# A change to a kernel

A Trainium2 kernel in raw Bass. Each change is traced through the code before it is run; then its result is given, and at the end why.

## The inputs

From the reference program:

~~~python
D_MODEL = 1024
BATCH = 1
SEQ = 512
DEPTH = 1
DEC_BATCH = 1
DEC_SEQ = 64
PAST_LEN = 128
CHUNK = 64
H_M = 4
HD_M = 128
D_M = H_M * HD_M
CONV_W = 4
H_FOX = 8
HD_FOX = 64
D_FOX = H_FOX * HD_FOX
FOX_BLOCK = 128
H_MEM = 4
HD_MEM = 128
D_MEM = H_MEM * HD_MEM
N_MEM = 256
N_BRANCH = 3
SPLIT_SIZES = (D_M, D_M, D_M, D_M, H_M, H_M, D_FOX, D_FOX, D_FOX, H_FOX, D_MEM, N_BRANCH * D_MODEL)
N_IN = 4 * D_M + 2 * H_M + 3 * D_FOX + H_FOX + D_MEM + N_BRANCH * D_MODEL
PEER_HEADS = 8
PEER_DQ = 256
N_KEYS = 128
N_EXPERTS = N_KEYS * N_KEYS
PEER_TOPK = 16
PEER_BLOCK = 256
EPS = 1e-6
kernel_name = 'hybrid_mlstm_fox_peer_stream'
~~~

The reference program's inputs, by name, type and shape:

~~~text
x_prompt: float32 [1, 512, 1024]
x_sample: float32 [1, 64, 1024]
mem_prompt: float32 [1, 256, 1024]
cache_fox_k: float32 [1, 1, 128, 8, 64]
cache_fox_v: float32 [1, 1, 128, 8, 64]
cache_fox_lf: float32 [1, 1, 128, 8]
state_mlstm_c: float32 [1, 1, 4, 128, 128]
state_mlstm_n: float32 [1, 1, 4, 128]
state_mlstm_m: float32 [1, 1, 4]
state_conv: float32 [1, 1, 3, 1024]
cache_mem_k: float32 [1, 1, 256, 4, 128]
cache_mem_v: float32 [1, 1, 256, 4, 128]
norm_mix: float32 [1, 1024]
w_in: float32 [1, 1024, 7184]
conv_w: float32 [1, 4, 1024]
conv_b: float32 [1, 1024]
b_m_i: float32 [1, 4]
b_m_f: float32 [1, 4]
norm_m_head: float32 [1, 512]
b_fox_f: float32 [1, 8]
norm_mem: float32 [1, 1024]
w_mem_kv: float32 [1, 1024, 1024]
w_up_m: float32 [1, 512, 1024]
w_up_f: float32 [1, 512, 1024]
w_up_c: float32 [1, 512, 1024]
w_out: float32 [1, 1024, 1024]
norm_ffn: float32 [1, 1024]
peer_wq: float32 [1, 1024, 2048]
peer_keys: float32 [1, 8, 2, 128, 128]
peer_u: float32 [1, 16384, 1024]
peer_v: float32 [1, 16384, 1024]
norm_final: float32 [1024]
~~~

## The kernel

This version passes the check below. Parts that the changes do not touch are left out, as marked.

~~~python
from contextlib import ExitStack
import concourse.bass as bass
from concourse import mybir
F32 = mybir.dt.float32
BF16 = mybir.dt.bfloat16
U32 = mybir.dt.uint32
ALU = mybir.AluOpType
ACT = mybir.ActivationFunctionType
AX = mybir.AxisListType
P = 128
D = 1024
KT = D // P
TP, TS = 512, 64
T = TP + TS
HALF = T // 2
NTT = 5
NMEM = 256
# ... lines 18 to 23 left out
NKEY = 128
# ... lines 25 to 30 left out
N_T, N_SMALL, N_MEMK, N_MEMV, N_MV, N_FV = 8, 1, 4, 4, 4, 4
U_T = 0
# ... lines 33 to 45 left out
RAW, RING = 4, 8
MQ, MK, FQ, FK, CQ, MO = 0, 4, 8, 12, 16, 20
# ... lines 48 to 53 left out
C_MIX, C_FFN, C_FIN, C_MEM, C_HEAD, C_CW, C_CB, C_ZB, C_IB = 0, 8, 16, 24, 32, 36, 68, 76, 77
N_PAR = 78
NSP = P
TD = T - NSP
NST = TOPK * NPH
RG = 6
NFT = 4
HP = P // 2
# ... lines 62 to 129 left out
def program(nc, a, o):
    ctx = ExitStack()
    with ctx:
        BASE = (nc.sbuf_base + 63) // 64 * 64
        used = [BASE]
        def place(name, offset, shape, dt):
            return nc.alloc_sbuf_tensor_at(name, shape, dt, offset=offset)
        def sb(name, shape, dt):
            size = 2 if dt == BF16 else 4
            n = size
            for x in shape[1:]:
                n *= x
            t = place(name, used[0], shape, dt)
            used[0] += (n + 31) // 32 * 32
            return t
        def sem(name):
            return ctx.enter_context(nc.semaphore(name))
        ps = ctx.enter_context(nc.psum_tensor("ps", [P, 8, 512], F32))
        xT = sb("xT", [P, KT, T], F32)
        act_hi = sb("act_hi", [P, KT, T], BF16)
        act_lo = sb("act_lo", [P, KT, T], BF16)
        raw = sb("raw", [P, RAW, 1024], F32)
        w_hi = sb("w_hi", [P, RING, 1024], BF16)
        w_lo = sb("w_lo", [P, RING, 1024], BF16)
        par = sb("par", [P, N_PAR], F32)
        ones = sb("ones", [P, P], F32)
        ident = sb("ident", [P, P], F32)
        causal = sb("causal", [P, P], F32)
        identb = sb("identb", [P, P], BF16)
        maskneg = sb("maskneg", [P, P], BF16)
        iota = sb("iota", [P, P], F32)
# ... lines 161 to 166 stand in the diff
        mix_sq = place("mix_sq", ARENA, [P, KT, T], F32)
        mem_x = place("mem_x", ARENA + 8 * T * 4, [P, KT, NMEM], F32)
        mem_sq = place("mem_sq", ARENA + 8 * T * 4 + 8192, [P, KT, NMEM], F32)
        mem_h = place("mem_h", ARENA + 8 * T * 4 + 8192, [P, KT, NMEM], F32)
        mix_h = place("mix_h", ARENA + 8 * T * 4 + 16384, [P, KT, T], F32)
        used[0] = ARENA + 24 * T * 4
        V0 = used[0]
        mv = sb("mv", [P, NTT, 512], F32)
        fv = sb("fv", [P, NTT, 512], F32)
        qz = place("qz", V0, [P, 2, 2, T], F32)
        mg_hi = place("mg_hi", V0, [P, KT, T], BF16)
# ... lines 178 to 183 stand in the diff
        vc = sb("vc", [P, 2, 512], F32)
        kpast = sb("kpast", [P, HF // 2, PAST], F32)
        vpast = sb("vpast", [P, 512], F32)
        W0 = used[0]
        wk = sb("wk", [P, 5, T], F32)
        R0 = used[0]
        lsig = sb("lsig", [40, T], F32)
        m_row = sb("m_row", [4, T], F32)
        nM = sb("nM", [4, T], F32)
        cum = sb("cum", [P, 704], F32)
        c_row = sb("c_row", [4, T], F32)
        cum3 = place("cum3", used[0] - T * 4, [P, 704], BF16)
        pick3 = sb("pick3", [P, HF], BF16)
        cS = sb("cS", [P, NTT, HM], F32)
        stage = place("stage", R0, [P, 2, T], F32)
        zrow = place("zrow", W0, [40, T], F32)
        trow = place("trow", W0 + 2304, [40, T], F32)
# ... lines 201 to 207 left out
        xs = place("xs", W0 + 2 * T * 4, [P, KT, 3 + TS], F32)
        assert used[0] <= nc.sbuf_usable_end, used[0] - nc.sbuf_usable_end
        GSB = P * TBLK * 4
        qr = place("qr", ARENA, [P, 2, T], F32)
# ... lines 212 to 220 left out
        keys = place("keys", used[0], [P, NHC, NKEY], F32)
        eq3 = place("eq3", used[0], [P, 2, TOPK, HP], BF16)
# ... lines 223 to 225 left out
        gsb = place("gsb", ARENA, [P, 2, P, TBLK], F32)
# ... lines 227 to 261 left out
        fin_y = place("fin_y", ARENA, [P, KT, T], F32)
        fin_sq = place("fin_sq", ARENA + GSB, [P, KT, T], F32)
        fin_r = place("fin_r", ARENA + GSB + KT * T * 4, [P, T], F32)
# ... lines 265 to 273 left out
        raw_loaded = [sem(f"raw_loaded{i}") for i in range(RAW)]
        hi_ready, lo_ready, unit_used = sem("hi_ready"), sem("lo_ready"), sem("unit_used")
        mem_in, x_in, par_in, small_in, cw_in = sem("mem_in"), [sem("x_in0"), sem("x_in1")], sem("par_in"), sem("small_in"), sem("cw_in")
        keys_in = sem("keys_in")
        consts, filled = sem("consts"), sem("filled")
        n_sq, n_add, n_ssq, n_rms, n_inv = sem("n_sq"), sem("n_add"), sem("n_ssq"), sem("n_rms"), sem("n_inv")
        n_scaled, n_hi, n_lo = sem("n_scaled"), sem("n_hi"), sem("n_lo")
        t_evac, nat_evac, memk_evac = sem("t_evac"), sem("nat_evac"), sem("memk_evac")
        row_dve, row_act, c_turned, cS_ready = sem("row_dve"), sem("row_act"), sem("c_turned"), sem("cS_ready")
        xs_ready, conv_step, conv_y, conv_done = sem("xs_ready"), sem("conv_step"), sem("conv_y"), sem("conv_done")
        early_out, late_out, conv_out, state_out = sem("early_out"), sem("late_out"), sem("conv_out"), sem("state_out")
        m_bn, m_bc, m_s, m_arg, m_exp, m_mask = sem("m_bn"), sem("m_bc"), sem("m_s"), sem("m_arg"), sem("m_exp"), sem("m_mask")
        m_sw, m_acc, m_act, m_dve, m_ssq = sem("m_sw"), sem("m_acc"), sem("m_act"), sem("m_dve"), sem("m_ssq")
        m_kt, m_st = sem("m_kt"), sem("m_st")
        nb_sq, nb_hi, nb_dve, mo_sig = sem("nb_sq"), sem("nb_hi"), sem("nb_dve"), sem("mo_sig")
        q_apart, cum_zero, cum_split = sem("q_apart"), sem("cum_zero"), sem("cum_split")
        a_sc, a_max, a_neg, a_exp = sem("a_sc"), sem("a_max"), sem("a_neg"), sem("a_exp")
        a_rcp, a_norm, a_tr, a_pt = sem("a_rcp"), sem("a_norm"), sem("a_tr"), sem("a_pt")
        a_pv, a_oh, a_ol = sem("a_pv"), sem("a_oh"), sem("a_ol")
        g_ready, g_sig, g_prod, g_acc, g_mhi, g_mlo = (
            sem("g_ready"), sem("g_sig"), sem("g_prod"), sem("g_acc"), sem("g_mhi"), sem("g_mlo"))
        fill_half, fill_evac = sem("fill_half"), sem("fill_evac")
        gate_out = [sem("gate_out0"), sem("gate_out1")]
        gate_in = [sem(f"gate_in{i}") for i in range(GATE_SLOTS)]
        x2_ready = sem("x2_ready")
        q_evac, s_ready, tk1 = sem("q_evac"), sem("s_ready"), sem("tk1")
        tk, tk_exp, tk_turned, soft, paired = sem("tk"), sem("tk_exp"), sem("tk_turned"), sem("soft"), sem("paired")
        b_col, b_hot, b_prod, b_evac, b_written = (
            sem("b_col"), sem("b_hot"), sem("b_prod"), sem("b_evac"), [sem("b_written0"), sem("b_written1")])
        h_written = [sem("h_written0"), sem("h_written1")]
        gh_in = [sem("gh_in0"), sem("gh_in1")]
        gelu_done, w_mul, w_hi_done, w_lo_done = sem("gelu_done"), sem("w_mul"), sem("w_hi_done"), sem("w_lo_done")
        v_ready, acc_done = sem("v_ready"), sem("acc_done")
        half_kept, tok_turned, rows_known = sem("half_kept"), sem("tok_turned"), sem("rows_known")
# ... lines 308 to 313 stand in the diff
        @block.sync
        def _(sp):
            def load(src, slot, first, need):
# ... lines 317 to 324 stand in the diff
                    load(a["units"][i * RAW + k], k, False, i * RAW + k - RAW + 1)
            for n in range(U_PEER // RAW * RAW, U_PEER):
                load(a["units"][n], n % RAW, False, n - RAW + 1)
            with sp.Fori(0, NCH // RAW) as i:
                for k in range(RAW):
                    load(a["u_units"][i * RAW + k], (U_PEER + k) % RAW, False, i * RAW + (U_PEER + k - RAW + 1))
            for k in range(GRP):
                load(a["v_units"][k], (U_V + k) % RAW, False, U_V + k - RAW + 1)
            def load_gh(g, pg, need):
                if need is not None:
                    sp.wait_ge(w_mul, need)
                sp.dma_start(Gb[pg][:, :, :, :].rearrange("e b c t -> e b (c t)"),
                             gd[:, :, bass.ds(g * GRP, GRP), :].rearrange("b e c t -> e b (c t)")).then_inc(gh_in[pg], 16)
                sp.dma_start(Hb[pg][:, :, :], hd[bass.ds(g * GRP, GRP)].rearrange("c e t -> e c t")).then_inc(gh_in[pg], 16)
            def load_group(g, pg):
                load_gh(g, pg, (g - 1) * GRP)
                for k in range(GRP):
                    load(a["v_units"][g * GRP + k], (U_V + k) % RAW, False, g * GRP + (U_V + k - RAW + 1))
            for b in range(2):
                sp.wait_ge(b_written[b], NBLK // 2 * PIECES * 16)
            for b in range(2):
                sp.wait_ge(h_written[b], 8 * (NCH - 2 * GRP))
            load_gh(0, 0, None)
            for k in range(GRP, 2 * GRP):
                load(a["v_units"][k], (U_V + k) % RAW, False, U_V + k - RAW + 1)
            load_gh(1, 1, None)
            with sp.Fori(0, (NG - 4) // 2) as i:
                for b in range(2):
                    load_group(i * 2 + 2 + b, b)
            for b in range(2):
                sp.wait_ge(h_written[b], 8 * NCH)
            for g in range(NG - 2, NG):
                load_group(g, g % 2)
            for k in range(0, KT, 2):
                sp.wait_ge(n_scaled, 3 * KT + k + 2)
                sp.dma_start(o["y"][:, k:k + 2, :], fin_y[:, k:k + 2, :]).then_inc(y_out, 16)
            sp.wait_ge(y_out, KT // 2 * 16)
        @block.gpsimd
        def _(pool):
            pool.memset(ones[:, :], 1.0).then_inc(consts, 1)
            pool.memset(ident[:, :], 0.0).then_inc(filled, 1)
# ... lines 366 to 368 left out
            pool.memset(epsb[:, :], EPS).then_inc(consts, 1)
# ... lines 370 to 374 left out
            for m in (ident, identb):
# ... lines 376 to 381 left out
            def low_half(n, k):
                pool.wait_ge(hi_ready, n + 1)
                pool.tensor_tensor(w_lo[:, k % RING, :], raw[:, k % RAW, :], w_hi[:, k % RING, :],
                                   ALU.subtract).then_inc(lo_ready, 1)
# ... lines 386 to 398 left out
                low_half(U_PEER + m, U_PEER + m)
            for c in range(NCH):
                if c + RING < NCH:
                    low_half(U_PEER + RING + c, U_PEER + RING + c)
                for s in [s for s in range(NST) if row_chunk(s) == c]:
                    if s == 0:
                        pool.wait_ge(rows_known, 1)
                    fetch(s, a["u_rows"], (dot_done, s - RG + 1) if s >= RG else None)
            for s in range(NST):
                fetch(s, v_rows, (comb_done, s - RG + 1) if s >= RG else (dot_done, NST - (NST - 1 - s) % RG))
        @block.scalar
        def _(act):
# ... lines 411 to 417 stand in the diff
                act.dma_start(c0[:, :, :], a["c0"]).then_inc(small_in, 16)
                act.dma_start(n0[:, :], a["n0"]).then_inc(small_in, 16)
                act.dma_start(m0[:, :], a["m0"].rearrange("a h -> h a")).then_inc(small_in, 16)
                act.dma_start(m0b[:, :], a["m0"].broadcast_to((P, HM))).then_inc(small_in, 16)
                act.dma_start(kc[:, :, :], a["kc"]).then_inc(small_in, 16)
                act.dma_start(vc[:, :, :], a["vc"]).then_inc(small_in, 16)
                act.dma_start(kpast[:, :, :], a["kpast"]).then_inc(small_in, 16)
                act.dma_start(vpast[:, :], a["vpast"]).then_inc(small_in, 16)
            def square(x, sq, ready=None, tiles=range(KT)):
                for k in tiles:
                    if ready:
                        act.wait_ge(*ready(k))
                    act.activation(sq[:, k, :], x[:, k, :], ACT.Square).then_inc(n_sq, 1)
            def root(i, out, sums):
                act.activation(warm[:, i:i + 1], epsb[:, 0:1], ACT.Sqrt)
                act.wait_ge(n_ssq, i + 1)
                act.activation(out, sums, ACT.Sqrt, bias=epsb[:, 0:1], scale=1.0 / D).then_inc(n_rms, 1)
            def high(i, h, hi):
                for k in range(KT):
                    act.wait_ge(n_scaled, KT * i + k + 1)
                    act.activation(hi[:, k, :], h[:, k, :], ACT.Copy).then_inc(n_hi, 1)
            def high_half(n, k, load_count=None):
                act.wait_ge(raw_loaded[k % RAW], load_count)
                act.activation(w_hi[:, k % RING, :], raw[:, k % RAW, :], ACT.Copy).then_inc(hi_ready, 1)
            def high_unit(n):
                if n >= RING:
# ... lines 444 to 462 stand in the diff
                high_unit(n + RING)
            act.wait_ge(t_evac, N_T)
            act.dma_start(o["conv_p"], proj[:, 0:KT, TP - 3:TP]).then_inc(conv_out, 16)
            act.dma_start(o["conv_s"], proj[:, 0:KT, T - 3:T]).then_inc(conv_out, 16)
            high_unit(U_SMALL + RING)
            def silu(c):
                act.wait_ge(conv_y, c + 1)
                act.activation(proj[:, c, :], wk[:, 3 + c % 2, :], ACT.Silu).then_inc(conv_done, 1)
            for q in range(N_MEMK):
                act.wait_ge(unit_used, U_MEMK + q + 1)
                act.activation(mkT[:, q, :], ps[:, 2 + q % 2, 0:NMEM], ACT.Copy).then_inc(memk_evac, 1)
                high_unit(U_MEMK + q + RING)
# ... lines 475 to 480 left out
            for n in range(U_MEMV, U_MEMV + N_MEMV):
                high_unit(n + RING)
            act.activation(mvN[:, :, :], ps[:, 4:6, :], ACT.Copy).then_inc(nat_evac, 1)
# ... lines 484 to 486 left out
            for first, buf, convs in ((U_MV, mv, (3, 4)), (U_FV, fv, (5, 6, 7))):
                for k in range(4):
                    high_unit(first + k + RING)
                    if k < len(convs):
                        silu(convs[k])
                for t in (2, 3, 0, 1):
                    act.activation(buf[:, t, :], ps[:, 4 + t, :], ACT.Copy).then_inc(nat_evac, 1)
                act.activation(buf[0:TS, 4, :], ps[0:TS, 2 if buf is mv else 3, :], ACT.Copy).then_inc(nat_evac, 1)
# ... lines 495 to 497 left out
            def fill_out(x):
                t, half = x // 2, x % 2
                if half:
                    act.wait_ge(unit_used, U_FILL + t + 1)
                else:
                    act.wait_ge(fill_half, t + 1)
                cols = slice(half * HALF, (half + 1) * HALF)
# ... lines 505 to 513 left out
                act.activation(dst, ps[:, 6 + half, 0:HALF], ACT.Copy).then_inc(fill_evac, 1)
# ... lines 515 to 522 left out
            act.activation(trow[:, :], trow[:, :], ACT.Exp, scale=-1.0).then_inc(row_act, 1)
# ... lines 524 to 534 left out
            def head_square(h):
# ... lines 536 to 538 left out
                act.activation(wk[:, 4, :], proj[:, MK + h, :], ACT.Square).then_inc(nb_sq, 1)
            def head_roots(h):
                for half in range(2):
                    act.wait_ge(m_ssq, 2 * h + half + 1)
                    act.activation(wk[:, 4, half * HALF:(half + 1) * HALF], ps[:, 6 + half, 0:HALF], ACT.Sqrt,
                                   bias=epsb[:, 0:1], scale=1.0 / P).then_inc(fill_evac, 1)
            def head_high(h):
                act.wait_ge(nb_dve, N_NB * h + 4)
                act.activation(proj_b[:, MO + h, 0, :], proj[:, MK + h, :], ACT.Copy).then_inc(nb_hi, 1)
            act.wait_ge(small_in, 9 * 16)
            for h in range(HM):
                x0 = 2 * PRE_TILES + h * (H_PIECES // 3)
                for j in range(5):
# ... lines 552 to 557 left out
                    if j == 0:
                        act.wait_ge(m_dve, N_MD * h + 1)
                        act.activation(sm[:, 0, :], ps[:, 3, 0:TS], ACT.Exp, bias=m0b[:, h:h + 1]).then_inc(m_act, 1)
                        act.activation(wk[:, 2, 0:TP], ps[:, 4, :], ACT.Exp, scale=-1.0).then_inc(m_act, 1)
                        act.activation(wk[:, 2, TP:T], ps[:, 3, TS:2 * TS], ACT.Exp, scale=-1.0).then_inc(m_act, 1)
# ... lines 563 to 575 left out
                act.activation(wk[:, 3, 0:TP], ps[:, 5, :], ACT.Abs).then_inc(m_act, 1)
                act.activation(wk[:, 3, TP:T], ps[:, 3, 320:320 + TS], ACT.Abs).then_inc(m_act, 1)
# ... lines 578 to 589 left out
            def copy_turned(i):
# ... lines 591 to 596 left out
                if qi < 4:
                    act.activation(dst[:, 0:nb * P], ps[:, 2 + i % 2, 0:nb * P], ACT.Copy).then_inc(a_pt, 1)
                elif kind == "mem":
                    act.activation(dst.rearrange("p (b t) -> p b t", b=4)[:, 0:2, 0:TS],
                                   ps[:, 2 + i % 2, :].rearrange("p (b t) -> p b t", b=4)[:, 0:2, 0:TS],
                                   ACT.Copy).then_inc(a_pt, 1)
                else:
                    act.activation(dst[:, 0:TS], ps[:, 2 + i % 2, 0:TS], ACT.Copy)
                    act.activation(dst[0:TS, P:P + TS], ps[0:TS, 2 + i % 2, P:P + TS], ACT.Copy).then_inc(a_pt, 1)
            def out_high(i):
# ... lines 607 to 613 left out
                act.activation(proj_b[:, slot, 0, qi * P:qi * P + n], ps[:, 4 + out_index(i) % 2, 0:n],
                               ACT.Copy).then_inc(a_oh, 1)
# ... lines 616 to 619 left out
            for i in range(len(items)):
# ... lines 621 to 636 left out
                if i == HF * NTT + 6:
                    act.wait_ge(early_out, 5 * 16)
                    act.wait_ge(a_pv, HF * NTT)
# ... lines 640 to 650 left out
            def merged_high(j):
                act.wait_ge(g_acc, merged_count(j))
                act.activation(mg_hi[:, j, :], proj[:, acc_slot(j), :], ACT.Copy).then_inc(g_mhi, 1)
# ... lines 654 to 678 left out
            def keep_half(q):
                at = slice(q // (NHC // 2) * HP, (q // (NHC // 2) + 1) * HP)
                act.wait_ge(s_ready, q + 1)
                act.activation(S3[at, q % (NHC // 2), :], ps[at, 5 + 2 * (q % 2), 0:NKEY], ACT.Copy).then_inc(half_kept, 1)
            for q in range(NHC):
                n = U_WQ + q
                act.wait_ge(unit_used, n + 1)
                if q >= 2:
                    keep_half(q - 2)
                act.activation(qr[:, q % 2, :].rearrange("p (a b) -> p a b", a=2),
                               ps[:, 2 * (q % 2):2 * (q % 2) + 2, 0:HALF], ACT.Copy).then_inc(q_evac, 1)
# ... lines 690 to 692 left out
            def chunk(j, k, first=False):
                c = j * BODY + k
                act.wait_ge(unit_used, j * BODY + (U_PEER + k + 1))
# ... lines 696 to 706 left out
            def two_bodies(it, first=False):
                for b in range(2):
                    for k in range(BODY):
# ... lines 710 to 714 left out
                        if k:
                            s, at = b * G_BODY + k - 1, (k - 1) * GT
                            act.wait_ge(b_prod, it * (2 * G_BODY) + (s + 1))
                            act.activation(gsb[:, b, :, at:at + GT].rearrange("p k u -> p u k"),
                                           ps[:, 2 + 2 * (s % 2):4 + 2 * (s % 2), :].rearrange("p a (u k) -> p (a u) k", k=P),
                                           ACT.Copy).then_inc(b_evac, 1)
# ... lines 721 to 736 left out
            def w_high(c, slot):
                act.wait_ge(w_mul, c + 1)
                act.activation(W_hi[:, slot, :], wb[:, slot % 2, :], ACT.Copy).then_inc(w_hi_done, 1)
# ... lines 740 to 752 left out
            with act.Fori(1, NCH // RING) as i:
                for k in range(RING):
                    act.wait_ge(unit_used, i * RING + (U_V - RING + k + 1))
                    high_half(None, U_V + k, i * (16 * RING // RAW) + 16 * ((U_V + k) // RAW + 1))
                    w_high(i * RING + (k - 2), (k - 2) % RING)
            for c in range(NCH - 2, NCH):
                w_high(c, c % RING)
            square(xT, fin_sq, lambda k: (acc_done, 5 if k < 4 else k + 3))
            root(3, fin_r[:, :].rearrange("p (a b) -> p a b", a=2), ps[:, 2:4, 0:HALF])
        @block.vector
        def _(dve):
            def norm(i, x, col, rs, h, hi, lo):
# ... lines 765 to 771 stand in the diff
                    if k and hi is not None:
                        dve.wait_ge(n_hi, KT * i + k)
                        dve.tensor_tensor(lo[:, k - 1, :], h[:, k - 1, :], hi[:, k - 1, :], ALU.subtract).then_inc(n_lo, 1)
            def add_square(i, k, sq):
                dve.wait_ge(n_sq, KT * i + k + 1)
# ... lines 777 to 796 stand in the diff
            dve.wait_ge(cw_in, 16)
            dve.tensor_copy(xs[:, :, 3:3 + TS], proj[:, 0:KT, TP:T]).then_inc(xs_ready, 1)
            dve.wait_ge(xs_ready, 1)
            rd = [0]
            def row(ins, wait=True):
                rd[0] += 1
                ins.then_inc(row_dve, 1)
                if wait:
                    dve.wait_ge(row_dve, rd[0])
            two = lambda x: x.rearrange("p (a b) -> p a b", a=2)
            step = 0
            for c in range(KT):
                y = wk[:, 3 + c % 2, :]
                w = [par[:, C_CW + 8 * j + c:C_CW + 8 * j + c + 1] for j in range(4)]
                if c >= 2:
                    dve.wait_ge(conv_done, c - 1)
                dve.tensor_scalar(y, proj[:, c, :], w[3], par[:, C_CB + c:C_CB + c + 1], ALU.mult,
                                  ALU.add).then_inc(conv_step, 1)
                step += 1
                for j in range(1, 4):
                    dve.wait_ge(conv_step, step)
                    dve.scalar_tensor_tensor(out=y[:, j:TP], in0=proj[:, c, 0:TP - j], scalar=w[3 - j],
                                             in1=y[:, j:TP], op0=ALU.mult, op1=ALU.add)
                    last = dve.scalar_tensor_tensor(out=y[:, TP:T], in0=xs[:, c, 3 - j:3 - j + TS], scalar=w[3 - j],
                                                    in1=y[:, TP:T], op0=ALU.mult, op1=ALU.add)
                    last.then_inc(conv_step if j < 3 else conv_y, 1)
                    step += j < 3
                if c == 0:
                    dve.wait_ge(unit_used, U_SMALL + 1)
                    row(dve.tensor_scalar(two(zrow[:, :]), ps[0:40, 0:2, 0:HALF], par[0:40, C_ZB:C_ZB + 1], None,
                                          ALU.add), False)
                    row(dve.tensor_scalar(two(c_row[:, :]), ps[64:68, 0:2, 0:HALF], par[64:68, C_IB:C_IB + 1], None,
                                          ALU.add), False)
            dve.wait_ge(row_act, 3)
            row(dve.scalar_tensor_tensor(out=lsig[:, :], in0=zrow[:, :], scalar=0.0, in1=trow[:, :],
                                         op0=ALU.min, op1=ALU.subtract))
            for lo_, hi_ in ((0, TP), (TP, T)):
                row(dve.tensor_tensor_scan(m_row[:, lo_:hi_], ones[0:4, 0:1].broadcast_to((4, hi_ - lo_)),
                                           lsig[0:4, lo_:hi_], 0.0, ALU.mult, ALU.add), hi_ == T)
            row(dve.tensor_tensor(c_row[:, :], c_row[:, :], m_row[:, :], ALU.subtract))
# ... lines 837 to 840 left out
            row(dve.tensor_scalar(nM[:, :], nM[:, :], -1.0, None, ALU.mult))
            row(dve.tensor_copy(cum[32:40, TP + PAST:704], lsig[32:40, TP:T]), True)
            row(dve.tensor_tensor_scan(cum[32:40, 0:TP], ones[32:40, 0:1].broadcast_to((8, TP)), lsig[32:40, 0:TP],
# ... lines 844 to 853 left out
            def head_root(h, half):
                root_ = wk[:, 4, half * HALF:(half + 1) * HALF]
                dve.wait_ge(fill_evac, norm_index(h) + half + 1)
                dve.reciprocal(root_, root_).then_inc(nb_dve, 1)
            def head_scale(h):
                out = proj[:, MK + h, :]
                dve.wait_ge(nb_dve, N_NB * h + 2)
                dve.scalar_tensor_tensor(out=out, in0=out, scalar=par[:, C_HEAD + h:C_HEAD + h + 1],
                                         in1=wk[:, 4, :], op0=ALU.mult, op1=ALU.mult).then_inc(nb_dve, 1)
                dve.wait_ge(nb_dve, N_NB * h + 3)
                dve.wait_ge(mo_sig, 1)
                dve.tensor_tensor(out, out, proj[:, MO + h, :], ALU.mult).then_inc(nb_dve, 1)
            def head_low(h):
                dve.wait_ge(nb_hi, h + 1)
                dve.tensor_tensor(proj_b[:, MO + h, 1, :], proj[:, MK + h, :], proj_b[:, MO + h, 0, :],
                                  ALU.subtract).then_inc(nb_dve, 1)
# ... lines 870 to 887 left out
            for h in range(HM):
# ... lines 889 to 899 left out
                def weigh(j):
# ... lines 901 to 905 left out
                    dve.tensor_tensor(buf[:, 0:rows], buf[:, 0:rows], causal[0:rows, 0:rows], ALU.mult).then_inc(m_mask, 1)
                    dve.wait_ge(m_mask, q + 1)
                    dve.wait_ge(m_s, q + 1)
                    dve.scalar_tensor_tensor(out=buf[:, 0:n], in0=ps[0:rows, j % 2, 0:n], scalar=SQRT_HM,
                                             in1=buf[:, 0:n], op0=ALU.mult, op1=ALU.mult).then_inc(m_sw, 1)
# ... lines 911 to 916 left out
                dve.tensor_tensor(sm[:, 1, :], sm[:, 0, :], proj[:, MQ + h, TP:T], ALU.mult).then_inc(m_dve, 1)
# ... lines 918 to 932 left out
                dve.tensor_scalar(wk[0:TS, 1, 0:P], ps[0:TS, 2, 0:P], ws[0:TS, 4:5], SQRT_HM, ALU.mult,
                                  ALU.mult).then_inc(m_dve, 1)
                dve.wait_ge(m_act, N_MA * h + 8)
                dve.tensor_tensor(wk[:, 3, :], wk[:, 3, :], wk[:, 2, :], ALU.max).then_inc(m_dve, 1)
                dve.wait_ge(m_dve, md + 4)
                dve.reciprocal(wk[:, 3, :], wk[:, 3, :]).then_inc(m_dve, 1)
# ... lines 939 to 943 left out
                dve.scalar_tensor_tensor(out=proj[:, MQ + h, 384:385], in0=n0[:, h:h + 1], scalar=ws[:, 5:6],
                                         in1=ps[:, 2, 384:385], op0=ALU.mult, op1=ALU.add).then_inc(m_dve, 1)
                dve.tensor_tensor(proj[:, MK + h, 0:TP], ps[:, 4, :], wk[:, 3, 0:TP], ALU.mult).then_inc(m_dve, 1)
                dve.tensor_tensor(proj[:, MK + h, TP:T], ps[:, 3, 256:256 + TS], wk[:, 3, TP:T], ALU.mult).then_inc(m_dve, 1)
                if h:
                    head_low(h - 1)
            def maxima(i):
# ... lines 951 to 957 left out
                dve.tensor_scalar(st[0:n, i % 2, 0:1], st[0:n, i % 2, 3:4], -scale_of(kind), None,
                                  ALU.mult).then_inc(a_neg, 1)
            def out_low(i):
# ... lines 961 to 967 left out
                dve.tensor_tensor(proj_b[:, slot, 1, qi * P:qi * P + n], ps[:, 4 + x % 2, 0:n],
                                  proj_b[:, slot, 0, qi * P:qi * P + n], ALU.subtract).then_inc(a_ol, 1)
            dve.wait_ge(fill_evac, fill_index(2 * N_PROJ - 1) + 1)
            def queries_apart(hp):
                for hh in range(2):
                    rows = slice(FD * hh, FD * hh + FD)
                    last = dve.tensor_copy(qz[rows, hp % 2, hh, :], proj[rows, FQ + hp, :])
                last.then_inc(q_apart, 1)
# ... lines 976 to 980 left out
            for i in range(len(items)):
# ... lines 982 to 994 left out
                dve.reciprocal(st[0:n, i % 2, 2:3], st[0:n, i % 2, 1:2]).then_inc(a_rcp, 1)
                dve.wait_ge(a_rcp, i + 1)
                dve.tensor_scalar(wk[0:n, i % 2, 0:cols], wk[0:n, i % 2, 0:cols], st[0:n, i % 2, 2:3], None,
                                  ALU.mult).then_inc(a_norm, 1)
# ... lines 999 to 1002 left out
            def merged_low(j):
                dve.wait_ge(g_mhi, j + 1)
                dve.tensor_tensor(mg_lo[:, j, :], proj[:, acc_slot(j), :], mg_hi[:, j, :], ALU.subtract).then_inc(g_mlo, 1)
            for r in range(N_GATE):
# ... lines 1007 to 1012 left out
                if j2:
                    dve.wait_ge(unit_used, U_MERGE + r // 2 + 1)
                else:
                    dve.wait_ge(g_ready, r // 2 + 1)
                dve.tensor_tensor(two((gate if b else acc)), ps[:, 2 * (r % 4):2 * (r % 4) + 2, 0:HALF], two(gate),
                                  ALU.mult).then_inc(g_prod, 1)
# ... lines 1019 to 1027 left out
            for j in range(KT):
                dve.wait_ge(unit_used, U_OUT + j + 1)
# ... lines 1030 to 1037 left out
            dve.wait_ge(n_lo, 3 * KT)
# ... lines 1039 to 1101 left out
            def dot(s):
                dve.wait_ge(rows_in[s % RG], 16 * (s // RG + 1))
                dve.tensor_tensor_reduce(out=rows[:, s % RG, :], in0=rows[:, s % RG, :], in1=tok, scale=1.0, scalar=0.0,
                                         op0=ALU.mult, op1=ALU.add, accum_out=dots[:, s:s + 1]).then_inc(dot_done, 1)
            full_tile(0)
            dve.scalar_tensor_tensor(out=rowf[:, :], in0=trip[:, 0, 0:NST], scalar=float(NKEY), in1=trip[:, 1, 0:NST],
                                     op0=ALU.mult, op1=ALU.add).then_inc(soft, 1)
# ... lines 1109 to 1130 left out
            dve.reciprocal(gs[:, 1, :], gs[:, 0, :]).then_inc(soft, 1)
# ... lines 1132 to 1147 left out
            dve.tensor_tensor(pair[:, 3, 0:TD], ps[:, 4, 0:TD], pair[:, 2, 0:TD], ALU.subtract).then_inc(paired, 1)
            dve.wait_ge(paired, 1)
            lanes = iota2[:, :, :].unsqueeze(1).broadcast_to((P, GT // 2, P, 2))
            def one_hots(s):
# ... lines 1152 to 1161 left out
                dve.tensor_tensor(hot_lo[:, c, :, :, :], hot1[:, c, :, :, :], of(3), ALU.mult).then_inc(b_hot, 1)
# ... lines 1163 to 1171 left out
            def unit_low(c):
                dve.wait_ge(hi_ready, U_V + c + 1)
                dve.tensor_tensor(w_lo[:, (U_V + c) % RING, :], raw[:, (U_V + c) % RAW, :], w_hi[:, (U_V + c) % RING, :],
                                  ALU.subtract).then_inc(lo_ready, 1)
# ... lines 1176 to 1179 left out
            dve.tensor_tensor(wsp[:, :], acts[:, :], share[:, :], ALU.mult).then_inc(wsp_done, 1)
            dve.wait_ge(wsp_done, 2)
            def combine(s):
# ... lines 1183 to 1185 left out
                dve.scalar_tensor_tensor(out=accS[:, :], in0=rows[:, s % RG, :], scalar=wsp[:, s:s + 1], in1=accS[:, :],
                                         op0=ALU.mult, op1=ALU.add).then_inc(comb_done, 1)
            def w_low(c):
                dve.wait_ge(w_hi_done, c + 1)
                dve.tensor_tensor(W_lo[:, c % RING, :], wb[:, c % 2, :], W_hi[:, c % RING, :],
                                  ALU.subtract).then_inc(w_lo_done, 1)
            for c in range(NCH):
# ... lines 1193 to 1197 left out
                dve.tensor_tensor(wb[:, c % 2, :].rearrange("p (b t) -> p b t", b=NBLK),
                                  Hb[g % 2][:, k, :].rearrange("p (b t) -> p b t", b=NBLK),
                                  Gb[g % 2][:, :, k, :], ALU.mult).then_inc(w_mul, 1)
# ... lines 1201 to 1206 left out
            for d in range(KT):
                dve.wait_ge(v_ready, d + 1)
                dve.tensor_tensor(xT[:, d, 0:TD], ps[:, d, 0:TD], xT[:, d, 0:TD], ALU.add).then_inc(acc_done, 1)
                if d == 3:
                    dve.wait_ge(sp_ready, 1)
                    for x in range(2):
                        dve.tensor_tensor(xT[:, 4 * x:4 * x + 4, TD:T], ps[:, x, :].rearrange("p (a b) -> p a b", a=4),
                                          xT[:, 4 * x:4 * x + 4, TD:T], ALU.add).then_inc(acc_done, 1)
                if d >= 4:
                    add_square(3, d - 3, fin_sq)
            for k in range(KT - 3, KT - 1):
                add_square(3, k, fin_sq)
            norm(3, xT, C_FIN, fin_r[:, :], fin_y, None, None)
        @block.tensor
        def _(pe):
            def sums(i, sq, out, n):
                pe.wait_ge(n_add, (KT - 1) * (i + 1))
                for half in range(len(out)):
                    last = pe.matmul(out[half], ones[:, :], sq[:, 0, half * n:(half + 1) * n], start=True, stop=True)
                last.then_inc(n_ssq, 1)
            def tile(slot, rhs_hi, rhs_lo, bank, kts=KT, width=P, c0_=0, n=HALF, halves=2, ready=None, split=n_lo):
                for k in range(kts):
                    if ready is not None:
                        pe.wait_ge(split, ready + k + 1)
                    col = k * width + c0_
                    for w, x in ((w_hi, rhs_hi), (w_hi, rhs_lo), (w_lo, rhs_hi)):
                        for half in range(halves):
                            last = pe.matmul(ps[:, bank + half, 0:n], w[:, slot, col:col + P],
                                             x(k)[:, half * n:(half + 1) * n],
                                             start=(k == 0 and w is w_hi and x is rhs_hi),
                                             stop=(k == kts - 1 and w is w_lo))
                return last
            def natural(first, u, hi, lo, frames, banks, freed=None):
                n = first + u
                pe.wait_ge(lo_ready, n + 1)
                for i, ((f0, nf), bank) in enumerate(zip(frames, banks)):
                    if freed and u == 0 and freed[i]:
                        pe.wait_ge(nat_evac, freed[i])
                    for k2 in range(2):
                        k = 2 * u + k2
                        for x, w in ((hi, w_hi), (lo, w_hi), (hi, w_lo)):
                            last = pe.matmul(ps[0:nf, bank, :], x[:, k, f0:f0 + nf],
                                             w[:, n % RING, k2 * 512:(k2 + 1) * 512],
                                             start=(k == 0 and x is hi and w is w_hi), stop=(k == KT - 1 and w is w_lo))
# ... lines 1251 to 1265 stand in the diff
            pe.wait_ge(n_rms, 2)
            for q in range(N_MEMK):
                pe.wait_ge(lo_ready, U_MEMK + q + 1)
                if q >= 2:
                    pe.wait_ge(memk_evac, q - 1)
                tile((U_MEMK + q) % RING, lambda k: mem_hi[:, k, :], lambda k: mem_lo[:, k, :], 2 + q % 2, n=NMEM,
                     halves=1, ready=None if q else KT).then_inc(unit_used, 1)
            for u in range(N_MEMV):
                natural(U_MEMV, u, mem_hi, mem_lo, [(0, P), (P, P)], [4, 5])
            frames = [(t * P, P) for t in (2, 3, 0, 1)] + [(TP, TS)]
            pe.wait_ge(memk_evac, N_MEMK)
            for u in range(N_MV):
                natural(U_MV, u, act_hi, act_lo, frames, [6, 7, 4, 5, 2], [0, 0, 1, 1, 0])
            for u in range(N_FV):
                natural(U_FV, u, act_hi, act_lo, frames, [6, 7, 4, 5, 3], [2, 3, 4, 5, 6])
            def fill(p):
# ... lines 1282 to 1289 left out
                for m in range(part * PIECE, (part + 1) * PIECE):
                    k = m // 3
                    w, x = ((w_hi, act_hi), (w_hi, act_lo), (w_lo, act_hi))[m % 3]
                    last = pe.matmul(ps[:, 6 + half, 0:HALF], w[:, n % RING, k * P:(k + 1) * P],
                                     x[:, k, half * HALF:(half + 1) * HALF], start=(m == 0), stop=(m == 3 * KT - 1))
                if part == 2:
                    last.then_inc(unit_used if half else fill_half, 1)
            for p in range(6 * PRE_TILES):
                fill(p)
            def head_sums(h):
                pe.wait_ge(nb_sq, h + 1)
                for half in range(2):
                    pe.wait_ge(fill_evac, norm_index(h) + half - 1)
                    pe.matmul(ps[:, 6 + half, 0:HALF], ones[:, :], wk[:, 4, half * HALF:(half + 1) * HALF],
# ... lines 1304 to 1306 left out
            for t in range(NTT):
                n = P if t < 4 else TS
                last = pe.transpose(ps[0:n, 2, 4 * t:4 * t + 4], c_row[:, t * P:t * P + n], ident[0:4, 0:4])
            last.then_inc(c_turned, 1)
# ... lines 1311 to 1314 left out
            for h in range(HM):
# ... lines 1316 to 1340 left out
                for j in range(5):
                    pe.wait_ge(m_sw, 5 * h + j + 1)
                    if j < 4:
                        sw = wk[:, j % 2, 0:TP - P * j]
                        pe.matmul(ps[:, 4, P * j:TP], mv[:, j, P * h:P * (h + 1)], sw, start=(j == 0), stop=(j == 3))
                        pe.matmul(ps[:, 5, P * j:TP], ones[:, :], sw, start=(j == 0), stop=(j == 3)).then_inc(m_acc, 1)
# ... lines 1347 to 1362 left out
                pe.transpose(ps[0:TS, 2, 0:P], kT[:, TP:T], ident[:, :]).then_inc(m_kt, 1)
# ... lines 1364 to 1373 left out
                pe.matmul(ps[:, 2, 384:385], wk[0:TS, 1, 0:P], ones[0:TS, 0:1], start=True, stop=True).then_inc(m_st, 1)
# ... lines 1375 to 1397 left out
            def att_values(i):
# ... lines 1399 to 1404 left out
                for b, (s0, ns) in enumerate(blocks):
                    last = pe.transpose(ps[0:ns, 2 + i % 2, b * P:b * P + n], wk[0:n, i % 2, s0:s0 + ns], ident[0:n, 0:n])
                last.then_inc(a_tr, 1)
            def att_out(i):
# ... lines 1409 to 1417 left out
                for b, (s0, ns) in enumerate(blocks):
# ... lines 1419 to 1424 left out
                    last = pe.matmul(ps[r0:r0 + rows, 4 + x % 2, 0:n], v, wk[0:ns, 2 + i % 2, b * P:b * P + n],
                                     start=(b == 0), stop=(b == len(blocks) - 1))
                last.then_inc(a_pv, 1)
# ... lines 1428 to 1446 left out
            pe.wait_ge(a_ol, HF * NTT // 2 + HC * NTT)
            pe.wait_ge(fill_evac, 2 * (N_PROJ + N_GATE + HM))
            pe.wait_ge(nb_dve, N_NB * HM)
            for u in range(N_JP * NB):
                n, s0 = U_MERGE + u, branch_slot[u % NB]
                pe.wait_ge(lo_ready, n + 1)
                for j2 in range(2):
# ... lines 1454 to 1456 left out
                    last = tile(n % RING, lambda k: proj_b[:, s0 + k, 0, :], lambda k: proj_b[:, s0 + k, 1, :],
                                2 * (r % 4), kts=4, width=2 * P, c0_=j2 * P)
                    last.then_inc(unit_used if j2 else g_ready, 1)
            pe.wait_ge(g_prod, N_GATE)
            for j in range(KT):
# ... lines 1462 to 1465 left out
                tile(n % RING, lambda k: mg_hi[:, k, :], lambda k: mg_lo[:, k, :], 2 * (j % 2),
                     ready=None if j else 0, split=g_mlo).then_inc(unit_used, 1)
            sums(2, proj[:, 0:KT, :], [ps[:, 4, 0:HALF], ps[:, 5, 0:HALF]], HALF)
            def key_scores(q):
# ... lines 1470 to 1478 left out
                last = pe.matmul(ps[at, 5 + 2 * (q % 2), 0:NKEY], qr[:, q % 2, TD - HP:TD], keys[:, q, :], start=True, stop=True)
                last.then_inc(s_ready, 1)
            pe.wait_ge(n_rms, 3)
            pe.wait_ge(keys_in, 16)
            for q in range(NHC):
# ... lines 1484 to 1487 left out
                tile(n % RING, a_hi, a_lo, 2 * (q % 2), ready=None if q else 2 * KT).then_inc(unit_used, 1)
# ... lines 1489 to 1497 left out
            def g_step(it, b, k, first=False):
# ... lines 1499 to 1503 left out
                for u in range(GT):
# ... lines 1505 to 1507 left out
                    last = pe.matmul(out, turned, hot_lo[:, e, u // 2, :, u % 2], start=False, stop=True)
# ... lines 1509 to 1518 left out
            for x in range(KT):
                last = pe.transpose(ps[:, 6 + x // 4, x % 4 * P:(x % 4 + 1) * P], proj[:, 8 + x, TD:T], ident[:, :])
# ... lines 1521 to 1525 left out
            for c in range(3):
                for t in range(NFT - 1):
                    pe.transpose(ps[:, 2 + c, t * P:(t + 1) * P], trip[:, c, (t + 1) * P:(t + 2) * P], ident[:, :])
                for x in range(2):
                    at = slice(x * HP, (x + 1) * HP)
                    last = pe.matmul(ps[at, 2 + c, TD - HP:TD], trip[at, c, NFT * P:T], ident[at, at], start=True, stop=True)
# ... lines 1532 to 1577 left out
            for half in range(2):
                last = pe.matmul(ps[:, 2 + half, 0:HALF], ones[:, :], fin_sq[:, KT - 1, half * HALF:(half + 1) * HALF],
# ... lines 1580 to 1586 left out
def kernel(**x):
# ... lines 1588 to 1612 left out
    units = np.concatenate([
# ... lines 1614 to 1618 left out
    par = np.zeros((P, N_PAR), f32)
    for col, name in ((C_MIX, "norm_mix"), (C_FFN, "norm_ffn"), (C_FIN, "norm_final"), (C_MEM, "norm_mem")):
# ... lines 1621 to 1670 left out
~~~

## The check

Each version is built for the chip and then run in the instruction-level simulator with its race detector on. The run must end, and the outputs must be finite and agree with the reference within bounds. A version can fail by a data race, a semaphore race, a deadlock, NaN or inf, wrong values, a read of memory that it has not written, or a refusal by the build. The simulator fills memory that was never written with NaN and refuses most reads of bytes that still belong to an earlier tile. The race detector takes semaphore waits and drains, with what follows from them, as order. Queue order serves between TensorE's matmuls and transposes, except in the row-tile case below; on another engine it does not order a compute instruction's write after an earlier compute instruction's read, whatever the distance. It also counts as data races, when nothing orders them, two engines on one PSUM bank and 32-partition quadrant, reads included; two matmuls from different row tiles of one tiling mode into one bank and quadrant; and two Pool instructions in which different Q7 cores both read or both write the same 16 partitions, the cores being counted from each operand's start partition. A wait on an engine's compute instruction covers its earlier compute instructions. Most reads of SBUF or PSUM bytes last written under another tensor's name are refused, padding included.

## Change 1, to the kernel above

~~~diff
--- before.py
+++ after.py
@@ -161,6 +161,7 @@
         epsb = sb("epsb", [P, 1], F32)
         oneb = sb("oneb", [P, 1], F32)
         warm = sb("warm", [P, 4], F32)
+        rx = sb("rx", [P, 2, NTT], F32)
         ARENA = used[0]
         proj = place("proj", ARENA, [P, 24, T], F32)
         proj_b = place("proj_b", ARENA, [P, 24, 2, T], BF16)
@@ -178,6 +179,8 @@
         mg_lo = place("mg_lo", V0 + KT * T * 2, [P, KT, T], BF16)
         mem_hi = place("mem_hi", V0, [P, KT, NMEM], BF16)
         mem_lo = place("mem_lo", V0 + 4096, [P, KT, NMEM], BF16)
+        raw_hi = place("raw_hi", V0 + 8192, [P, KT, T], BF16)
+        raw_lo = place("raw_lo", V0 + 8192 + KT * T * 2, [P, KT, T], BF16)
         mkT = sb("mkT", [P, HC, NMEM], F32)
         mvN = sb("mvN", [P, 2, 512], F32)
         kc = sb("kc", [P, HC, NMEM], F32)
@@ -308,6 +311,7 @@
         rows_in = [sem(f"rows_in{i}") for i in range(RG)]
         dot_done, acts_done, wsp_done = sem("dot_done"), sem("acts_done"), sem("wsp_done")
         comb_done, sp_ready = sem("comb_done"), sem("sp_ready")
+        x_hi, x_lo, r0_spread, r0_kept = sem("x_hi"), sem("x_lo"), sem("r0_spread"), sem("r0_kept")
         y_out = sem("y_out")
         items = attention_items()
         block = ctx.enter_context(nc.Block())
@@ -317,8 +321,10 @@
                 if not first:
                     sp.wait_ge(lo_ready, need)
                 sp.dma_start(raw[:, slot, :], src).then_inc(raw_loaded[slot], 16)
+            sp.dma_start(par[:, :], a["par"]).then_inc(par_in, 16)
+            load(a["units"][0], 0, True, 0)
             sp.wait_ge(x_in[0], 16)
-            for n in range(RAW):
+            for n in range(1, RAW):
                 load(a["units"][n], n, True, 0)
             with sp.Fori(1, U_PEER // RAW) as i:
                 for k in range(RAW):
@@ -411,7 +417,6 @@
             for half in range(2):
                 rows = slice(half * KT // 2, (half + 1) * KT // 2)
                 act.dma_start(xT[:, rows, :], a["xT"][:, rows, :]).then_inc(x_in[half], 16)
-            act.dma_start(par[:, :], a["par"]).then_inc(par_in, 16)
             def load_small():
                 act.wait_ge(cum_zero, 1)
                 act.dma_start(cum[32:40, TP:TP + PAST], a["lf_past"]).then_inc(small_in, 16)
@@ -444,19 +449,25 @@
                     act.wait_ge(unit_used, n - RING + 1)
                 high_half(n, n, 16 * (n // RAW + 1))
             act.wait_ge(consts, 8)
-            square(xT, mix_sq, lambda k: (x_in[k // (KT // 2)], 16))
+            act.activation(warm[:, 3:4], epsb[:, 0:1], ACT.Sqrt)
             act.wait_ge(par_in, 16)
-            for n in range(RAW):
-                high_unit(n)
+            for k in range(KT):
+                act.wait_ge(x_in[k // (KT // 2)], 16)
+                act.activation(raw_hi[:, k, :], xT[:, k, :], ACT.Copy, scale=par[:, C_MIX + k:C_MIX + k + 1]).then_inc(x_hi, 1)
+                if k in (0, 3, 5, 7):
+                    high_unit((k + 1) // 2)
+                square(xT, mix_sq, None, [k])
             act.dma_start(mem_x[:, :, :], a["memT"]).then_inc(mem_in, 16)
             act.dma_start(xs[:, :, 0:3], a["conv_state"]).then_inc(cw_in, 16)
-            root(0, wk[:, 1, :].rearrange("p (a b) -> p a b", a=2), ps[:, 0:2, 0:HALF])
+            root(0, rx[:, 0, :], ps[:, 6, 0:NTT])
+            act.wait_ge(r0_spread, 1)
+            act.activation(wk[:, 1, :], ps[:, 6:8, :].rearrange("p a b -> p (a b)")[:, 0:T], ACT.Copy).then_inc(r0_kept, 1)
             high(0, mix_h, act_hi)
             act.wait_ge(mem_in, 16)
             square(mem_x, mem_sq)
             for n in range(RAW, RING + 4):
                 high_unit(n)
-            root(1, wk[:, 0, 0:NMEM], ps[:, 4, 0:NMEM])
+            root(1, wk[:, 0, 0:NMEM], ps[:, 6, 0:NMEM])
             high(1, mem_h, mem_hi)
             load_small()
             for n in range(U_T + 4, U_T + N_T):
@@ -765,7 +776,10 @@
                 dve.wait_ge(n_rms, i + 1)
                 dve.reciprocal(rs, rs).then_inc(n_inv, 1)
                 dve.wait_ge(n_inv, i + 1)
+                scaled(i, x, col, rs, h, hi, lo)
+            def scaled(i, x, col, rs, h, hi, lo, beside=lambda k: None):
                 for k in range(KT + 1):
+                    beside(k)
                     if k < KT:
                         dve.scalar_tensor_tensor(out=h[:, k, :], in0=x[:, k, :], scalar=par[:, col + k:col + k + 1],
                                                  in1=rs, op0=ALU.mult, op1=ALU.mult).then_inc(n_scaled, 1)
@@ -777,20 +791,31 @@
                 if k > 1:
                     dve.wait_ge(n_add, (KT - 1) * i + k - 1)
                 dve.tensor_tensor(sq[:, 0, :], sq[:, 0, :], sq[:, k, :], ALU.add).then_inc(n_add, 1)
-            for k in range(1, KT):
-                add_square(0, k, mix_sq)
             dve.wait_ge(par_in, 16)
-            norm(0, xT, C_MIX, wk[:, 1, :], mix_h, act_hi, act_lo)
+            for k in range(KT):
+                dve.wait_ge(x_hi, k + 1)
+                dve.scalar_tensor_tensor(out=raw_lo[:, k, :], in0=xT[:, k, :], scalar=par[:, C_MIX + k:C_MIX + k + 1],
+                                         in1=raw_hi[:, k, :], op0=ALU.mult, op1=ALU.subtract).then_inc(x_lo, 1)
+                if k:
+                    add_square(0, k, mix_sq)
+            dve.wait_ge(n_rms, 1)
+            dve.reciprocal(rx[:, 1, :], rx[:, 0, :]).then_inc(n_inv, 1)
+            dve.wait_ge(r0_kept, 1)
             def copy_tile(k):
                 dve.wait_ge(unit_used, U_T + k + 1)
-                dve.tensor_copy(proj[:, k, :].rearrange("p (a b) -> p a b", a=2),
-                                ps[:, 2 * (k % 2):2 * (k % 2) + 2, 0:HALF]).then_inc(t_evac, 1)
-            for k in range(3):
-                copy_tile(k)
+                dve.tensor_tensor(proj[:, k, :].rearrange("p (a b) -> p a b", a=2),
+                                  ps[:, 2 * (k % 3):2 * (k % 3) + 2, 0:HALF],
+                                  wk[:, 1, :].rearrange("p (a b) -> p a b", a=2), ALU.mult).then_inc(t_evac, 1)
+            copy_tile(0)
+            copy_tile(1)
+            scaled(0, xT, C_MIX, wk[:, 1, :], mix_h, act_hi, act_lo, lambda k: copy_tile(2) if k == 4 else None)
+            copy_tile(3)
             for k in range(1, KT):
                 add_square(1, k, mem_sq)
-            copy_tile(3)
+            copy_tile(4)
             norm(1, mem_x, C_MEM, wk[:, 0, 0:NMEM], mem_h, mem_hi, mem_lo)
+            for k in range(5, N_T):
+                copy_tile(k)
             for k in range(4, N_T):
                 copy_tile(k)
             dve.wait_ge(t_evac, N_T)
@@ -1251,15 +1276,30 @@
                 last.then_inc(unit_used, 1)
             a_hi, a_lo = (lambda k: act_hi[:, k, :]), (lambda k: act_lo[:, k, :])
             pe.wait_ge(consts, 8)
-            sums(0, mix_sq, [ps[:, 0, 0:HALF], ps[:, 1, 0:HALF]], HALF)
-            pe.wait_ge(n_rms, 1)
+            spots = [t * P for t in range(4)] + [T - P]
+            row0 = ps[:, 6:8, :].rearrange("p a b -> p (a b)")
+            xg0 = (lambda k: raw_hi[:, k, :]), (lambda k: raw_lo[:, k, :])
             for k in range(N_T):
-                if k == 4:
-                    sums(1, mem_sq, [ps[:, 4, 0:NMEM]], NMEM)
+                if k == 6:
+                    pe.wait_ge(r0_kept, 1)
+                    sums(1, mem_sq, [ps[:, 6, 0:NMEM]], NMEM)
                 pe.wait_ge(lo_ready, U_T + k + 1)
-                if k >= 2:
-                    pe.wait_ge(t_evac, k - 1)
-                tile((U_T + k) % RING, a_hi, a_lo, 2 * (k % 2), ready=None if k else 0).then_inc(unit_used, 1)
+                if k >= 3:
+                    pe.wait_ge(t_evac, k - 2)
+                tile((U_T + k) % RING, *xg0, 2 * (k % 3), ready=None if k else 0, split=x_lo).then_inc(unit_used, 1)
+                if k == 0:
+                    pe.wait_ge(n_add, KT - 1)
+                    for t, t0 in enumerate(spots):
+                        last = pe.matmul(ps[:, 6, t:t + 1], mix_sq[:, 0, t0:t0 + P], ones[:, 0:1], start=True, stop=True)
+                    last.then_inc(n_ssq, 1)
+                if k == 1:
+                    pe.wait_ge(n_inv, 1)
+                    for t in range(4):
+                        pe.matmul(row0[:, t * P:(t + 1) * P], rx[:, 1, t:t + 1].broadcast_to((P, P)), ident[:, :], start=True,
+                                  stop=True)
+                    pe.matmul(row0[:, TP:T], rx[TS:P, 1, 4:5].broadcast_to((P - TS, P)), ident[TS:P, TS:P], start=True,
+                              stop=True).then_inc(r0_spread, 1)
+            pe.wait_ge(n_lo, KT)
             pe.wait_ge(lo_ready, U_SMALL + 1)
             pe.wait_ge(t_evac, N_T)
             tile(U_SMALL % RING, a_hi, a_lo, 0).then_inc(unit_used, 1)
~~~

### Trace

1. Hunks in order.
 - `rx` [P,2,5] F32: 40 bytes, padded to 64, placed before `ARENA`.
 - `raw_hi` and `raw_lo` at V0+8192 and V0+17408, 9216 bytes each.
 - New semaphores `x_hi`, `x_lo`, `r0_spread`, `r0_kept`.
 - SP: `par` and unit 0 are loaded before the `x_in[0]` wait; the act queue loses `par`.
 - ACT: scaled copies to `raw_hi`, interleaved units and squares; `root(0)` from bank 6 into `rx`; spread row from banks 6-7 into `wk[:,1,:]`; `root(1)` from bank 6.
 - DVE: `norm` split into `scaled`; `raw_lo`; `copy_tile` multiplies by `wk[:,1,:]` from banks 2*(k%3); new order of `copy_tile` calls.
 - PE: T tiles on raw x with three bank pairs, row sums into bank 6, spread into banks 6-7, `sums(1)` into bank 6, then `pe.wait_ge(n_lo, KT)`.

2. Do the new places collide? `mem_hi`/`mem_lo` end at V0+8192, where `raw_hi` begins. `raw_lo` ends at V0+26624. `mv` and `fv` cover 20480 bytes, `mkT` runs to 24576, `mvN` to 28672, so `raw_lo` overlaps `fv`, `mkT` and part of `mvN`. The first of these to be written is `mkT`, after `act.wait_ge(unit_used, U_MEMK + q + 1)`. PE starts and completes matmuls in program order, so that count covers the T tiles' reads. Closed.

3. Is `raw_hi`/`raw_lo` produced before it is read? ACT writes `raw_hi[:,k]` with `x_hi`; DVE waits `x_hi` k+1 and writes `raw_lo`, raising `x_lo`; tile 0 waits `x_lo` 1..8 through `split=x_lo`. Closed. ACT's scale reads `par` after `par_in` 16.

4. Row sums. PE waits `n_add` 7, then five one-column matmuls write `ps[:,6,0:5]`, each with `start=True` on its own column. No group stays open, so clearing the bank's bits costs nothing. ACT waits `n_ssq` 1 and writes `rx[:,0,:]`; DVE waits `n_rms` 1 and writes `rx[:,1,:]`; PE waits `n_inv` 1. Spot 4 starts at 448, so partitions 64..127 hold tokens 512..575, matching `rx[TS:P, 1, 4:5]` and `row0[:, TP:T]`.

5. Do the spread matmuls meet a bank or row-tile conflict? Four K=128 matmuls fill bank 6, columns 0..511; the K=64 one from partition 64 writes only bank 7. Two row tiles never share a bank here. Overwriting columns 0:5 of bank 6 follows ACT's read through `n_rms` and `n_inv`. ACT reads both banks after `r0_spread` 1. `sums(1)` into bank 6 waits `r0_kept` 1. Each output stays inside a single bank.

6. Does `proj` overwrite `mix_sq` too early? Both start at `ARENA`; `proj[:,0..7]` is exactly `mix_sq`. `copy_tile(0)` follows `r0_kept`, which follows `n_ssq`, hence PE's read and all seven adds. Closed by `dve.wait_ge(r0_kept, 1)`.

7. Deadlock trial. Tiles 0, 1, 2 use banks 0-1, 2-3, 4-5. Tile 3 waits `t_evac` 1, given by `copy_tile(0)`. `scaled(0)` alternates with ACT's `high(0)`, and at k=4 copies tile 2. Then `copy_tile(3)`, the seven mem adds (`n_add` 14), `copy_tile(4)`. Tile 4 needs `t_evac` 2 and tile 5 needs 3, both available. Unit 11 on ACT needs `unit_used` 4. Before k=6, `sums(1)` needs `n_add` 14 and `r0_kept`; then `root(1)` and `norm(1)` proceed. Tile 6 needs `t_evac` 4, tile 7 needs 5. The chain advances.

8. DVE's tail after `norm(1)`. The added lines are `for k in range(5, N_T): copy_tile(k)`. The next lines are unchanged context: `for k in range(4, N_T): copy_tile(k)`. Is that old loop removed? It carries no minus sign, and the hunk's new length of 31 lines includes it. So the order is 0, 1, 2, 3, 4, 5, 6, 7, 4, 5, 6, 7, and `t_evac` runs to 12.

9. Do the repeated copies wait for anything? Each waits `unit_used` U_T+k+1, already met. So they only start earlier or later according to DVE's own pace, while every consumer is released at `t_evac` 8, which the first copy of tile 7 gives.

10. PE at the same point: `pe.wait_ge(t_evac, N_T)` passes at 8, the wait on `n_lo` KT is long met, and `tile(U_SMALL % RING, a_hi, a_lo, 0)` writes banks 0 and 1. The repeated `copy_tile(6)` reads 2*(6%3)=0, banks 0-1. No wait on either side separates that DVE read from the PE write: DVE needs only U_T+7 units, and PE needs only eight evacuations. This is an unordered access to one bank and quadrant, which the Trainium skill's PSUM page says collides and raises an error when the two engines access it at the same time.

11. ACT likewise: `act.wait_ge(t_evac, N_T)` then `act.dma_start(o["conv_p"], proj[:, 0:KT, TP-3:TP])` and `conv_s`. The repeated `copy_tile(4)` writes `proj[:,4,:]` after the eighth increment, so DMA reads and DVE writes on the same bytes are unordered too.

12. DVE's own `dve.wait_ge(t_evac, N_T)` also passes at 8, so `tensor_copy(xs..., proj[:, 0:KT, TP:T])` may read tile 7's second write unfinished. The Trainium skill's VectorE page says the drain between DVE instructions does not make such a read-after-write safe.

13. Values as well: the repeated `copy_tile(4)` reads banks 2-3, which then hold tile 7 (7%3=1), so `proj[:,4,:]` receives tile 7's product. This is wrong on every schedule, but appears only in the comparison at the end.

14. Weighing. The new normalization path closes under its waits. The leftover loop leaves DVE rewriting `proj[:,4..7]` and rereading banks 0-5 after consumers were released at 8. The race detector should meet the unordered conv DMA read and the PSUM conflict on banks 0-1 during the run, before outputs are compared. The forecast is a data race, with wrong values behind it.

Verdict before the run: it fails with a data race (chance of passing: 2 in 100).

### Result

The version read memory that it had not written, or went out of bounds.

~~~text
RuntimeError: Attempt to read data for sbuf tensor w_hi_53 (id: 10) accessed memory that's uninitialized
~~~

## Trying a fix

The message names an uninitialized read of `w_hi_53`. In ACT's new loop, `if k in (0, 3, 5, 7)` with `high_unit((k + 1) // 2)` converts units 0, 2, 3 and 4. Unit 1 is skipped, so ring slot 1 of `w_hi` stays unwritten. Unit 2's copy nevertheless raises `hi_ready` to 2. That count releases Pool's `low_half(1, 1)`, likely called in a left-out line, which subtracts `w_hi[:, 1, :]`. The following `range(RAW, RING + 4)` converts unit 4 again. The change's index line set this off. A repair must yield units 0, 1, 2, 3 once each in order; `k // 2` does so at the same four places. Separately, the leftover `range(4, N_T)` loop repeats four evacuations, as steps 8 to 13 found, and must go.

~~~diff
--- before.py
+++ after.py
@@ -456,5 +456,5 @@
                 act.activation(raw_hi[:, k, :], xT[:, k, :], ACT.Copy, scale=par[:, C_MIX + k:C_MIX + k + 1]).then_inc(x_hi, 1)
                 if k in (0, 3, 5, 7):
-                    high_unit((k + 1) // 2)
+                    high_unit(k // 2)
                 square(xT, mix_sq, None, [k])
             act.dma_start(mem_x[:, :, :], a["memT"]).then_inc(mem_in, 16)
@@ -816,6 +816,4 @@
             norm(1, mem_x, C_MEM, wk[:, 0, 0:NMEM], mem_h, mem_hi, mem_lo)
             for k in range(5, N_T):
-                copy_tile(k)
-            for k in range(4, N_T):
                 copy_tile(k)
             dve.wait_ge(t_evac, N_T)
~~~

At k = 0, 3, 5, 7 the index gives 0, 1, 2, 3, and the later range starts at 4, so `hi_ready` again counts units in order. Eight evacuations leave `t_evac` at exactly 8, which releases the conv DMAs, `xs` copy and small tile only after the last one. No space or semaphore is added. The remaining risk is an overlap or wait in left-out lines around `raw_hi`, `trow` or banks 6 and 7; the printed chain closes. Chance of passing: 88 in 100.

The patched version passed the check.

The pass confirms the two edits together. Neither hunk was run alone, so removing the repeated copies is not proven necessary by a run, and the patched version was not run on a chip. The patch cures the skipped conversion and gives up nothing of the change: the interleaving keeps its four places. The call of `low_half` for unit 1 was a guess at a left-out line, marked "likely" in the cause.

## Why change 1 failed

The rule is that a wait on a counting semaphore vouches for a slot only if the increments that it waits for must include one that covers that slot's write: its own, or a later one that covers it, such as that of a later compute instruction on the same engine. `high_half` raises `hi_ready` whichever slot it writes. Before the change, `for n in range(RAW): high_unit(n)` kept count and index equal.

On a chip, slot 1 would hold leftover bytes, used both for `w_lo` and for the second T tile, with no error raised (not run).

The trace in hindsight. Step 1 names "interleaved units", but no later step evaluates `(k + 1) // 2`. Step 7 goes straight to unit 11 and takes the first four conversions for granted. Comparing the four indices with the removed `for n in range(RAW): high_unit(n)` would have shown the gap.

The duplicate copies of steps 8 to 12 stand in the failing version and are gone from the patched version, but they lie after the first run of all the T-tile copies, while the Pool read comes before the second tile. Step 14 therefore ranked a later fault first; its race was not seen in a run. Its sentence that the new normalization path closes under its waits holds for the sums and the spread, but not for the weights of the second T tile, which reads slot 1 of `w_hi`.

Step 13 is too definite: a memory-key tile writes bank 2 (`2 + q % 2`) and may do so before the repeated `copy_tile(4)` reads it, so the bytes need not be tile 7's product.

To carry over. When a plain loop over ring units is folded into another loop through an index formula, list every index the formula yields against the old range. A semaphore that counts conversions does not show which slot was written.
